# A change to a kernel

A Trainium2 kernel in raw Bass. Each change is traced through the code before it is run; then its result is given, and at the end why.

## The inputs

From the reference program:

~~~python
D_MODEL = 1024
BATCH = 1
SEQ = 256
DEPTH = 1
F32 = jnp.float32
RMS_EPS = 1e-6
N_ATTN_HEADS = 8
ATTN_HEAD_DIM = 64
ATTN_W = N_ATTN_HEADS * ATTN_HEAD_DIM
IDX_HEADS = 16
IDX_DIM = 32
IDX_Q = IDX_HEADS * IDX_DIM
TOPK_MAX = 256
Q_BLOCK = 64
N_BUCKETS = 32
MAX_DISTANCE = 128
RWKV_HEADS = 8
RWKV_HEAD = 64
RWKV_W = RWKV_HEADS * RWKV_HEAD
DECAY_LORA = 64
ICLR_LORA = 64
GATE_LORA = 128
RWKV_IN = 3 * RWKV_W + DECAY_LORA + ICLR_LORA + GATE_LORA
GN_EPS = 64e-5
RWKV_START = 3 * ATTN_W + IDX_Q + IDX_DIM + IDX_HEADS
N_IN = RWKV_START + RWKV_IN + 2 * D_MODEL
IN_SPLITS = (ATTN_W, 2 * ATTN_W, 3 * ATTN_W, 3 * ATTN_W + IDX_Q,
             3 * ATTN_W + IDX_Q + IDX_DIM, RWKV_START,
             RWKV_START + RWKV_IN, RWKV_START + RWKV_IN + D_MODEL)
RWKV_SPLITS = (RWKV_W, 2 * RWKV_W, 3 * RWKV_W, 3 * RWKV_W + DECAY_LORA,
               3 * RWKV_W + DECAY_LORA + ICLR_LORA)
N_EXPERTS = 64
N_GROUPS = 8
TOPK_GROUPS = 4
MOE_TOPK = 8
EXPERT_FF = 256
def setup_inputs(seed=0):
    out = dict(first_inputs(seed))
    for name, value in second_inputs(seed + 1).items():
        if name != "x":
            out[name + "_2"] = value
    return out
def setup_inputs(seed=0):
    import zlib
    import numpy as np
    out = dict(_drawn_inputs(seed))
    spreads = {}
    factors = {'k_k': 5.738,
     'k_a': 5.149,
     'lnx_g': 5.054,
     'lnx_b': 5.701,
     'ev_norm_2': 2.919,
     'diff_lq1_2': 8.0,
     'diff_subln_2': 5.138,
     'mla_g_cq_2': 8.0,
     'mla_g_ckv_2': 8.0,
     'od_norm_2': 6.136,
     'xa_norm_2': 8.0,
     'xa_mem_norm_2': 8.0,
     'final_norm_2': 2.819}
    for name, (base, spread) in spreads.items():
        noise = np.random.default_rng([zlib.crc32(name.encode()), seed]).standard_normal(out[name].shape)
        drawn = base * np.exp(spread * noise) if base else spread * noise
        out[name] = jnp.asarray(drawn.astype(out[name].dtype))
    for name, factor in factors.items():
        out[name] = (out[name] * factor).astype(out[name].dtype)
    return out
~~~

## The kernel

This version passes the check below. Parts that the changes do not touch are left out, as marked.

~~~python
import math
from contextlib import ExitStack
import numpy as np
import concourse.bass as bass
from concourse import mybir
F32 = mybir.dt.float32
FR = mybir.dt.float32r
I32 = mybir.dt.int32
ACT = mybir.ActivationFunctionType
ALU = mybir.AluOpType
AX = mybir.AxisListType
P = 128
S = 256
TT = S // P
D = 1024
DC = D // P
DH = 64
QH = 8
# ... lines 19 to 21 left out
C = 64
NC = S // C
NE = 64
FF = 256
EC = FF // P
CAP = 64
FIXED, WIDE, WHOLE, TWINS, UNITS = 4, 4, 28, 16, 46
NOVF = UNITS // 2
NBLK = FIXED + WIDE + WHOLE + TWINS + NOVF
GRP = 8
LEAD = GRP - FIXED
# ... lines 33 to 35 left out
BIG = 1.0e30
TAKEN = -3.0e38
DECAY = math.exp(-0.5)
# ... lines 39 to 44 stand in the diff
_at = 0
for _name, _rows in COLS:
    COL[_name] = _at
# ... lines 48 to 68 left out
BLOCKS = block_order()
# ... lines 70 to 75 left out
def first_rows():
    rows, n = [], 0
    for kind, i in BLOCKS:
# ... lines 79 to 106 left out
    for n, (kind, i) in enumerate(BLOCKS):
        for half in range(2):
# ... lines 109 to 134 left out
class Stage:
    def __init__(self, nc, name):
        self.nc, self.name = nc, name
        self.ctx = ExitStack()
# ... lines 139 to 148 left out
        for sem in self.sems:
# ... lines 150 to 152 left out
    def sbuf(self, name, shape, dtype=F32):
        return self.ctx.enter_context(self.nc.sbuf_tensor(f"{self.name}_{name}", shape, dtype))
    def sem(self, name):
        sem = self.ctx.enter_context(self.nc.semaphore(f"{self.name}_{name}"))
        self.sems.append(sem)
        return sem
    def block(self):
        return self.nc.Block()
class Chain:
    def __init__(self, eng, sem):
        self.eng, self.sem, self.n = eng, sem, 0
    def step(self, ins):
        self.n += 1
        ins.then_inc(self.sem, 1)
        self.eng.wait_ge(self.sem, self.n)
        return ins
class Weights:
    def __init__(self, nc, ctx):
        self.slots = ctx.enter_context(nc.sbuf_tensor("weight_ring", [P, RING, SLOT], F32))
        self.landed = [ctx.enter_context(nc.semaphore(f"weights_landed_{i}")) for i in range(RING)]
        self.filled = ctx.enter_context(nc.semaphore("banks_filled"))
        self.n_filled = 0
        self.done_at = {}
        self.items = []
        self.index = {}
        self.issued = 0
        self.chosen = self.chosen_ready = None
        self.chosen_seen = False
        self.held = self.expert = None
    def plan(self, stage, key, source, chunks, cols):
        self.index[key] = len(self.items)
        self.items.append((stage, source, chunks, cols))
    def view(self, key):
        n = self.index[key]
        _, _, chunks, cols = self.items[n]
# ... lines 188 to 191 left out
    def load(self, sp, n):
        _, source, chunks, cols = self.items[n]
        if n >= RING:
            sp.wait_ge(self.filled, self.done_at[n - RING])
        dst = self.slots[:, n % RING, 0:chunks * cols].rearrange("p (c n) -> p c n", c=chunks)
# ... lines 197 to 208 left out
class Hybrid:
    def __init__(self, nc, dram, out):
        self.nc, self.dram, self.out = nc, dram, out
        self.ctx = ExitStack()
        self.layer, self.scan, self.mixing, self.shifts = ExitStack(), ExitStack(), ExitStack(), ExitStack()
        self.psum = self.ctx.enter_context(nc.psum_tensor("psum", [P, 8, 512], F32))
        self.w = Weights(nc, self.ctx)
        self.fetched = [self.ctx.enter_context(nc.semaphore(f"rows_{i}_fetched")) for i in range(8)]
# ... lines 217 to 220 left out
    def plan_weights(self):
        d, w = self.dram, self.w
        def wide(stage, name, src, rows_by_chunk, c0, ncols, step=None):
            rows = src.shape[0]
            nk = rows // P
            step = step or SLOT // nk
            how = "(c p) n -> p c n" if rows_by_chunk else "(p c) n -> p c n"
            for i in range(0, ncols, step):
                n = min(step, ncols - i)
                w.plan(stage, (name, i // step), src.rearrange(how, p=P)[:, :, c0 + i:c0 + i + n], nk, n)
        z = d["w_in"][0]
        ada = d["ada_w"][0].rearrange("(p c) n -> p c n", p=P)
# ... lines 233 to 243 stand in the diff
        wide("z", "w_v", z, False, W_V, 512)
        wide("z", "w_iq", z, False, W_IQ, 512)
# ... lines 246 to 251 left out
        wide("moe", "sh_gate", d["sh_gate"][0], False, 0, FF)
        wide("moe", "sh_up", d["sh_up"][0], False, 0, FF)
        wide("moe", "sh_down", d["sh_down"][0], True, 0, D)
        def expert(s, h, name, how, chunks, cols):
            kind, i = BLOCKS[s]
# ... lines 257 to 284 left out
        for i in range(2):
            stage = f"layer{i}"
# ... lines 287 to 294 left out
    def weight_loads(self, block, name):
# ... lines 296 to 299 left out
        done = set(names[:names.index(name) + 1]) if name in names else self.finished
# ... lines 301 to 313 left out
    def products(self, name, units):
# ... lines 315 to 326 left out
        with Stage(nc, name) as st:
            filled, base = w.filled, w.n_filled
            drained = {"act": st.sem("drained_by_act"), "dve": st.sem("drained_by_dve")}
            steps = {"act": st.sem("act_steps"), "dve": st.sem("dve_steps")}
            n = {"act": 0, "dve": 0}
            done = {}
# ... lines 333 to 345 left out
            def halves(t, item):
                _, _, chunks, cols = w.items[w.index[items[item]]]
# ... lines 348 to 364 left out
            with nc.Block() as block:
# ... lines 366 to 388 left out
                def drains(eng, who):
                    chain = Chain(eng, steps[who])
                    upto = splits(eng, who)
                    if first_split < len(items):
                        for i, (a, b) in enumerate(parts):
                            if who == "act":
                                nc.scalar.activation(oh[:, a:b], operand[:, a:b], ACT.Copy).then_inc(op_high, 1)
# ... lines 396 to 400 left out
                    for i, u in enumerate(units):
                        upto(u["item"] + 1)
                        if u["engine"] == who:
                            eng.wait_ge(filled, base + i + 1)
                            if u["order"] > 1:
                                eng.wait_ge(drained[who], u["order"] - 1)
                            u["drain"](eng, self.psum[:, i % BANKS, :], chain).then_inc(drained[who], 1)
# ... lines 408 to 413 left out
    def start(self):
        nc, d, w, ps = self.nc, self.dram, self.w, self.psum
# ... lines 416 to 418 left out
        self.ident = K("identity", [P, P])
# ... lines 420 to 423 left out
        self.rwT = K("rwkv_out", [P, 4, S], self.mixing)
        self.blockones = K("head_block_ones", [P, P], self.mixing)
# ... lines 426 to 430 left out
        self.pair = K("pair_masks", [P, 2, C], self.scan, "right")
        self.restart = K("chunk_restart", [P, S], self.scan, "right")
# ... lines 433 to 438 stand in the diff
            c1, gain = st.sbuf("c_silu", [P, DC]), st.sbuf("gain", [P, DC])
            stat, sq = st.sbuf("stat", [P, 8]), st.sbuf("square", [P, TT, D])
            diag, factor = st.sbuf("diagonal", [P, TT, P]), st.sbuf("factor", [P, S])
            m4, cols = st.sbuf("modulation_rows", [P, 512]), st.sbuf("modulation_columns", [P, 2, DC])
            (c_landed, ident_landed, x_landed, gain_landed, bias_landed, strict_landed, rows_landed) = (st.sem(x) for x in (
                "c_landed", "identity_landed", "x_landed", "gain_landed", "bias_landed", "strict_landed", "rows_landed"))
            (silu, repeated, x_turned, rows_turned, rows_copied, half_sum, summed, rooted, diag_made, spread, m4_made, cols_turned, cols_made,
             steps, normed, act_done) = (st.sem(x) for x in (
# ... lines 447 to 459 left out
            base = w.n_filled
# ... lines 461 to 463 left out
            with nc.Block() as block:
                self.weight_loads(block, "mod1")
                @block.scalar
                def _(act):
                    act.dma_start(c1[:], d["c"][0].rearrange("(p c) -> p c", p=P)).then_inc(c_landed, 16)
                    act.dma_start(self.ident[:], d["c_ident"]).then_inc(ident_landed, 16)
                    for t in range(TT):
                        act.dma_start(self.x[:, t, :], d["x"][0, t * P:(t + 1) * P, :]).then_inc(x_landed, 16)
                    act.dma_start(self.brow[:], d["ada_b"][0].rearrange("(j n) -> j n", n=512)).then_inc(bias_landed, 16)
# ... lines 473 to 477 left out
                    nc.scalar.activation(sq[:, 1, :], self.x[:, 1, :], ACT.Square, accum_out=stat[:, 1:2]).then_inc(half_sum, 1)
# ... lines 479 to 481 left out
                    nc.scalar.activation(stat[:, 2:4], stat[:, 0:2], ACT.Sqrt).then_inc(rooted, 1)
                    for name, n in COLS:
                        src = d[name]
                        src = src[0] if name != "r_k" else src[0].rearrange("h e -> (h e)")
                        act.dma_start(rows[COL[name]:COL[name] + n, :], src.rearrange("(r p) -> r p", p=P)).then_inc(rows_landed, 16)
# ... lines 487 to 490 left out
                    for c in range(4, DC):
                        nc.scalar.activation(self.hT[:, c, :], self.hT[:, c, :], ACT.Identity, bias=cols[:, 0, c:c + 1],
                                             scale=cols[:, 1, c:c + 1]).then_inc(act_done, 1)
                    act.wait_ge(act_done, 4)
                @block.tensor
                def _(pe):
# ... lines 497 to 505 left out
                    for k in range(DC):
                        self.matvec(pe, ("mod1", k), 4, k)
                        if k == 4:
                            pe.wait_ge(diag_made, TT)
                            pe.wait_ge(strict_landed, 16)
# ... lines 511 to 523 stand in the diff
                @block.vector
                def _(dve):
                    v, ch = nc.vector, Chain(dve, steps)
                    dve.wait_ge(ident_landed, 16)
                    v.tensor_copy(self.pick[:], self.ident[0:12, 0:12].unsqueeze(2).to_broadcast([12, 12, 32])).then_inc(repeated, 1)
                    dve.wait_ge(silu, 1)
                    v.tensor_copy(self.c32[:], c1[:].unsqueeze(2).to_broadcast([P, DC, 32])).then_inc(repeated, 1)
# ... lines 531 to 537 left out
                    for t in range(TT):
                        v.tensor_scalar(diag[:, t, :], self.ident[:], stat[:, 2 + t:3 + t], None, ALU.mult).then_inc(diag_made, 1)
                    dve.wait_ge(spread, 1)
                    ch.step(v.tensor_copy(factor[:], ps[:, 5, 0:S]))
                    dve.wait_ge(x_turned, 1)
                    for b in range(4):
                        v.tensor_tensor(self.hT[:, 2 * b:2 * b + 2, :], ps[:, b, :].rearrange("p (c s) -> p c s", c=2),
                                        factor[:].unsqueeze(1).to_broadcast([P, 2, S]), ALU.mult).then_inc(normed, 1)
                    dve.wait_ge(normed, 4)
                    dve.wait_ge(w.filled, base + DC)
# ... lines 548 to 554 stand in the diff
                    for c in range(4):
                        ch.step(v.tensor_scalar(self.hT[:, c, :], self.hT[:, c, :], cols[:, 1, c:c + 1], cols[:, 0, c:c + 1],
                                                ALU.mult, ALU.add))
                    dve.wait_ge(rows_turned, 1)
                    v.tensor_copy(self.col[:], ps[:, 7, 0:NCOL]).then_inc(rows_copied, 1)
                    dve.wait_ge(rows_copied, 1)
    def matvec(self, pe, key, bank, k):
# ... lines 562 to 575 stand in the diff
        return self.col[p0:p1, at:at + 1]
    def count_unit(self, j, layer=0):
        w = self.w
        w.n_filled += 1
        w.done_at[w.index[(("xa_wkv", layer), j)]] = w.n_filled
        return w.n_filled
    def norm(self, name, x, dst, gain_dram, modulate=None, out_dram=None, tokens=None, normed=None, also=None):
        nc = self.nc
        with Stage(nc, name) as st:
            g = st.sbuf("gain", [P, D])
            y = st.sbuf("normed", [P, TT, D]) if normed is None else normed
            done = tokens if tokens is not None else y
            stat = st.sbuf("stat", [P, 8])
            landed, stored = st.sem("gain_landed"), st.sem("stored")
            half_sum, summed, rooted, ready, turned = (st.sem(s) for s in ("half_summed", "summed", "rooted", "ready", "turned"))
            drained, steps = {"act": st.sem("drained_by_act"), "dve": st.sem("drained_by_dve")}, st.sem("dve_steps")
            with nc.Block() as block:
                self.weight_loads(block, name)
                def drain(eng, who, copy):
                    for b in range(0 if who == "dve" else 1, 4, 2):
                        eng.wait_ge(turned, b + 1)
                        copy(dst[:, 2 * b:2 * b + 2, :],
                             self.psum[:, b, :].rearrange("p (c s) -> p c s", c=2)).then_inc(drained[who], 1)
                    eng.wait_ge(drained[who], 2)
                @block.scalar
                def _(act):
                    act.dma_start(g[:], gain_dram.partition_broadcast(P)).then_inc(landed, 16)
# ... lines 603 to 607 left out
                    nc.scalar.activation(stat[:, 2:4], stat[:, 0:2], ACT.Sqrt).then_inc(rooted, 1)
                    if out_dram is not None:
                        for t in range(TT):
                            act.wait_ge(ready, t + 1)
                            act.dma_start(out_dram[:, t, :], y[:, t, :]).then_inc(stored, 16)
# ... lines 613 to 651 left out
    def hold(self, bank, n):
        for _ in range(n):
            self.nc.tensor.matmul(self.psum[:, bank, 0:S], self.ident[:, :], self.strict[:, 0, :], start=True, stop=True)
    def norm_twice(self, loads, early):
        nc, ps, d = self.nc, self.psum, self.dram
        x, dst = self.x, self.hT
        with Stage(nc, "ev_norm") as st:
            g, gc, ge = st.sbuf("gain", [P, D]), st.sbuf("gain_columns", [P, DC]), st.sbuf("even_gain_columns", [P, DC])
            y, sq, stat = st.sbuf("gained", [P, TT, D]), st.sbuf("square", [P, D]), st.sbuf("stat", [P, 16])
# ... lines 661 to 733 left out
    def to_features(self, key, item_chunks, actT, nk, m0, dst, engine, first=True, last=True, func=None, cols=P):
# ... lines 735 to 745 left out
    def to_tokens(self, key, actT, nk, c0, ncols, dst, engine, first=True, last=True):
# ... lines 747 to 771 left out
        for nm, dst in (("w_q", self.qT), ("w_k", self.kT)):
# ... lines 773 to 779 left out
    def rwkv(self):
        nc = self.nc
        with ExitStack() as keep:
            def T(name, shape):
                return keep.enter_context(nc.sbuf_tensor("rw_" + name, shape, F32))
            SC = [P, 4, S]
            gate, bonus, A, R, V, yT = (T(n, SC) for n in ("gate", "bonus", "A", "R", "V", "yT"))
# ... lines 787 to 795 left out
    def rwkv_prepare(self, gate, bonus, A, B, K, R, V, t1, pend):
        nc, col, w, ps = self.nc, self.column, self.w, self.psum
        SC = [P, 4, S]
        N = len(ZR_ORDER)
        with Stage(nc, "rwprep") as st:
# ... lines 801 to 804 left out
            iclr, pp, pprev = bonus, cum, decay
            stay, keep_k = st.sbuf("one_less_mu", [P, 14]), st.sbuf("one_less_k_a", [P, 4])
            (op_high, op_low, high_made, low_made, scaled, shifted, steps, columns_made, inputs_made, lora_filled, norm_filled,
             bonus_filled, decay_made, iclr_made, k_factor_made, squares_made, norms_made, cum_made, before_made, powers_made,
             products_made, rows_copied) = (st.sem(x) for x in (
                 "operand_high_made", "operand_low_made", "weights_high_made", "weights_low_made", "units_scaled", "units_shifted",
                 "dve_steps", "columns_made", "lora_inputs_made", "lora_filled", "norms_filled", "bonus_filled", "decay_made",
# ... lines 812 to 823 stand in the diff
            def halves(buf, t):
                return buf[:, t % 2, :].rearrange("p (c n) -> p c n", c=DC)
            def two(bank):
                return ps[:, bank, :].rearrange("p (c s) -> p c s", c=2)
            def quarter(b0, c):
                return ps[:, b0 + c // 2, (c % 2) * S:(c % 2 + 1) * S]
            with nc.Block() as block:
                self.weight_loads(block, "mod2")
                @block.tensor
                def _(pe):
                    def unit(t):
                        if t >= 3:
                            pe.wait_ge(shifted, t - 2)
                        if t == 0:
                            w.arrived(pe, ("w_zr", ZR_ORDER[0]))
                            wv = w.view(("w_zr", ZR_ORDER[0]))
# ... lines 840 to 856 left out
                        mm.then_inc(lora_filled, 1)
                    def head_sums(b0, sem):
# ... lines 859 to 885 stand in the diff
                    def high(t):
                        w.arrived(act, ("w_zr", ZR_ORDER[t]))
                        if t >= 3:
                            act.wait_ge(w.filled, done[t - 2])
                        a.activation(halves(wh, t), w.view(("w_zr", ZR_ORDER[t])), ACT.Copy).then_inc(high_made, 1)
                    def scale(t):
                        act.wait_ge(w.filled, done[t])
# ... lines 893 to 897 left out
                    for lo, hi in parts:
                        a.activation(oh[:, lo:hi], self.hT[:, lo:hi], ACT.Copy).then_inc(op_high, 1)
# ... lines 900 to 941 left out
                    act.wait_ge(powers_made, 1)
                    a.activation(pp[:], cum[:], ACT.Exp, scale=-DECAY).then_inc(powers_made, 1)
# ... lines 944 to 950 stand in the diff
                def _(dve):
                    v, ch = nc.vector, Chain(dve, steps)
                    def low(t):
                        dve.wait_ge(high_made, t)
                        v.tensor_tensor(halves(wl, t), w.view(("w_zr", ZR_ORDER[t])), halves(wh, t).bitcast(F32),
# ... lines 956 to 1019 left out
    def rwkv_chunks(self, head, B, K, V, BK, pend, gate, bonus, yT):
        nc = self.nc
        W = QH * DH
        with Stage(nc, "rwchunk") as st:
# ... lines 1024 to 1028 left out
            filled, act_done, steps = st.sem("filled"), st.sem("act_done"), st.sem("dve_steps")
# ... lines 1030 to 1098 left out
            with ExitStack() as scope, nc.Block() as block:
# ... lines 1100 to 1102 left out
                def product(b, a, x, sem):
                    for h in range(QH):
                        for lo in (0, C):
                            rows = slice(lo, lo + C)
# ... lines 1107 to 1109 left out
                def _(pe):
                    for q in range(2):
                        pe.wait_ge(xt_made, q + 1)
                        for h in range(QH):
                            for lo in (0, C):
                                rows = slice(lo, lo + C)
# ... lines 1116 to 1133 left out
                def _(act):
                    for q in range(2):
                        act.wait_ge(x_turned, q + 1)
                        nc.scalar.activation(X[:, q, :], ps[:, 6 + q, :], ACT.Copy).then_inc(x_made, 1)
                    for k in range(K_ALL):
# ... lines 1139 to 1141 left out
                        nc.scalar.activation(t1[k % 2], ps[:, k % 2, :], ACT.Copy).then_inc(t1_done, 1)
                @block.vector
                def _(dve):
# ... lines 1145 to 1148 left out
                    for q in range(2):
                        ch.step(v.tensor_tensor(by_head(XT[:, q, :]), by_head(LT[:, q, :]), mask(0), ALU.mult))
                        v.tensor_tensor(by_head(XT[:, q, :]), by_head(XT[:, q, :]),
                                        eye[:].unsqueeze(1).to_broadcast([P, QH, C]), ALU.add).then_inc(xt_made, 1)
# ... lines 1153 to 1169 left out
                        v.tensor_tensor(XT[:, q, :], XT[:, q, :], ps[:, 4 + q, :], ALU.add).then_inc(xtdone, 1)
                    dve.wait_ge(xtdone, K_ALL)
            with Stage(nc, "rwseq") as s2:
# ... lines 1173 to 1178 stand in the diff
                    def _(pe):
                        low = lambda n: C * (n % 2)
                        def of(t, i, n):
                            return t[low(n):low(n) + C, i, n // 2, :]
                        def out(n, kind, h):
                            lo, at, i = low(n), h % 2 * DH, h // 2 * DH
                            if kind == 0:
# ... lines 1186 to 1192 left out
                        def free(n, kind):
# ... lines 1194 to 1197 left out
                            for i in range(QH):
                                h = i if kind else i % 4 * 2 + i // 4
                                a, x = ((H(of(pairs, 0, n), place(h)), value(n, h)), None,
                                        (H(of(tok, 1, n), h), value(n, h)), (value(n, h), H(of(pairs, 2, n), place(h))))[kind]
                                mm = nc.tensor.matmul(out(n, kind, h), a, x, start=(h < 2), stop=False, skip_group_check=True)
                            mm.then_inc(free_parts, 1)
                        for kind in (0, 2, 3):
                            free(0, kind)
# ... lines 1206 to 1212 stand in the diff
                                mm = nc.tensor.matmul(out(n, 0, h), head(0, h, t0, t1_), S_(h), start=False, stop=True, skip_group_check=True)
                            mm.then_inc(pe_done, 1)
                            for h in range(QH):
# ... lines 1216 to 1222 stand in the diff
                                                      H(rhs[lo:lo + C, :], i), start=True, stop=True)
                            mm.then_inc(pe_done, 1)
# ... lines 1225 to 1227 left out
                            for h in range(QH):
                                mm = nc.tensor.matmul(out(n, 2, h), H(of(tok, 0, n), h), H(sa[lo:lo + C, :], place(h)), start=False,
                                                      stop=True, skip_group_check=True)
# ... lines 1231 to 1238 left out
                    def _(dve):
                        v = nc.vector
                        v.memset(state[:], 0.0).then_inc(dve_d, 1)
                        for n in range(NC):
# ... lines 1243 to 1251 left out
                            v.tensor_tensor(sv, sv, pend[:, :, n:n + 1].to_broadcast([P, 4, DH]), ALU.mult).then_inc(dve_d, 1)
                        dve.wait_ge(dve_d, 4 * NC + 1)
                    @block.scalar
                    def _(act):
                        for n in range(NC):
                            act.wait_ge(pe_done, 4 * n + 4)
                            nc.scalar.activation(yT[:, :, n * C:(n + 1) * C], by_head(ps[:, 6 + n % 2, 0:256]),
                                                 ACT.Copy).then_inc(act_d, 1)
                        act.wait_ge(act_d, NC)
        self.scan.close()
# ... lines 1262 to 1342 stand in the diff
        with Stage(nc, name) as st:
            logit = st.sbuf("logits", [P, 2, ns * TT, S])
# ... lines 1345 to 1347 left out
            scored, maxed, exped, normed, turned, copied, valued, stored = (st.sem(x) for x in (
                "scored", "maxed", "exped", "normed", "turned", "copied", "valued", "stored"))
            steps = st.sem("dve_steps")
            with nc.Block() as block:
                self.weight_loads(block, name)
                @block.tensor
                def _(pe):
                    for i in range(-1, n + 2):
# ... lines 1356 to 1363 left out
                        if 1 <= i <= n:
# ... lines 1365 to 1367 left out
                            else:
                                if i >= 4:
                                    pe.wait_ge(stored, i - 3)
# ... lines 1371 to 1443 left out
    def sparse_attention(self):
        nc, ps = self.nc, self.psum
        L = lambda n, s: self.keep(n, s, self.mixing)
        self.attnT = L("attn_out", [P, 4, S])
        rows = nc.dram_tensor("bias_rows", [QH, 2 * S], F32).ap()
        with Stage(nc, "dsa_keep") as keep:
            bias = keep.sbuf("bias", [P, QH, TT, S])
            with Stage(nc, "dsa") as st:
# ... lines 1452 to 1455 left out
                brow = st.sbuf("bias_row", [QH, 2 * S])
                vals, vout, stored, landed = st.sem("bias_values"), st.sem("bias_out"), st.sem("stored"), st.sem("landed")
                dots, drained, steps = st.sem("dots"), st.sem("drained"), st.sem("steps")
                w, gates = self.w, [("w_ga", i, self.ga) for i in range(4)] + [("w_gr", i, self.gr) for i in range(4)]
                base = w.n_filled
# ... lines 1461 to 1464 left out
                with nc.Block() as block:
                    self.weight_loads(block, "dsa")
                    @block.tensor
                    def _(pe):
# ... lines 1469 to 1481 left out
                        for g, (name, i, _) in enumerate(gates):
                            pe.wait_ge(drained, 8 + g + 1)
                            w.arrived(pe, (name, i))
                            wv = w.view((name, i))
# ... lines 1486 to 1491 left out
                    def _(act):
                        act.wait_ge(vout, 1)
                        act.dma_start(rows, brow[:]).then_inc(stored, 16)
                        act.wait_ge(stored, 16)
                        for h in range(QH):
                            src = bass.AP(tensor=rows.tensor, offset=h * 2 * S, ap=[[1, P], [P, TT], [1, S]])
                            act.dma_start(shifted[:, h], src).then_inc(landed, 16)
                        act.wait_ge(landed, 16 * QH)
                        for g, (_, i, dst) in enumerate(gates):
                            act.wait_ge(w.filled, base + g + 1)
                            nc.scalar.activation(dst[:, 2 * i:2 * i + 2, :], ps[:, g, :].rearrange("p (c s) -> p c s", c=2),
                                                 ACT.Sigmoid).then_inc(gated, 1)
                        act.wait_ge(gated, len(gates))
# ... lines 1505 to 1510 stand in the diff
                        for t in range(TT):
                            for b in range(8):
# ... lines 1513 to 1515 left out
                                w = self.iw[:, t, h0:h0 + 5:4].unsqueeze(2).to_broadcast([P, 2, S])
# ... lines 1517 to 1566 left out
    def residual(self, name, key, srcT, nk, c0, gate=None):
# ... lines 1568 to 1584 left out
    def moe(self):
        nc, ps, w, d = self.nc, self.psum, self.w, self.dram
# ... lines 1587 to 1590 left out
        with Stage(nc, "moe") as st:
# ... lines 1592 to 1605 left out
            NGRP, COLS = group(NBLK - 1) + 1, 2 * NBLK
            pos, posT = st.sbuf("place", [P, TT, NE]), st.sbuf("place_T", [NE, S])
            tab = [table[:, j * COLS:(j + 1) * COLS] for j in range(3)] + [table[:, 3 * COLS:]]
            order, cols, over = st.sbuf("order_key", [NE, NE]), st.sbuf("expert_columns", [NE, 12]), st.sbuf("over", [NE, NE])
# ... lines 1610 to 1614 left out
            chosen = st.sbuf("chosen_experts", [1, 2 * COLS], I32)
# ... lines 1616 to 1627 left out
            rows = nc.dram_tensor("expert_rows", [NBLK * CAP, D], F32).ap()
# ... lines 1629 to 1643 left out
            stored = [st.sem(f"block_out_{i}_stored") for i in range(3)]
            fetched = self.fetched
            w.chosen, w.chosen_ready = chosen, chosen_made
            base = w.n_filled
# ... lines 1648 to 1658 left out
            for s in range(NBLK):
                kind, last = BLOCKS[s][0], s + 1 if BLOCKS[s][0] == "wide" else s
# ... lines 1661 to 1682 left out
            def weights_of(name, s, h):
                kind = BLOCKS[s][0]
# ... lines 1685 to 1704 left out
            with nc.Block() as block:
                self.weight_loads(block, "moe")
                @block.tensor
                def _(pe):
                    for j, name in enumerate(("sh_gate", "sh_up")):
                        w.arrived(pe, (name, 0))
                        wv = w.view((name, 0))
# ... lines 1712 to 1727 left out
                    wv = w.view(("sh_down", 0))
# ... lines 1729 to 2125 left out
    def memory_unit(self, pe, j, bank, layer=0):
        nc, w, ps = self.nc, self.w, self.psum
        key = (("xa_wkv", layer), j)
        w.arrived(pe, key)
        wv = w.view(key)
# ... lines 2131 to 2139 left out
        dst = self.mkT[:, 2 * j:2 * j + 2, :] if j < 4 else self.mv[:, :, (j - 4) * 256:(j - 3) * 256]
# ... lines 2141 to 2152 left out
    def unit(self, key, groups, dst, src_view, engine, first=True, last=True, scale=None, func=None):
# ... lines 2154 to 2162 left out
        lo, hi = slice(0, 32), slice(32, 64)
# ... lines 2164 to 2179 left out
        nc, ps, d = self.nc, self.psum, self.dram
# ... lines 2181 to 2386 left out
        nc, ps = self.nc, self.psum
# ... lines 2388 to 2501 left out
        nc, ps, w, d = self.nc, self.psum, self.w, self.dram
        last, NG, scale = i == 1, 16, 256 ** -0.5
# ... lines 2504 to 2509 left out
        base = w.n_filled
        for t, key in enumerate(keys):
            w.done_at[w.index[key]] = base + t + 1
        w.n_filled = base + len(keys)
# ... lines 2514 to 2522 left out
        N = S + TT
        two = lambda bank: bank.rearrange("p (c s) -> p c s", c=2)
# ... lines 2525 to 3010 left out
~~~

## The check

Each version is built for the chip and then run in the instruction-level simulator with its race detector on. The run must end, and the outputs must be finite and agree with the reference within bounds. A version can fail by a data race, a semaphore race, a deadlock, NaN or inf, wrong values, a read of memory that it has not written, or a refusal by the build. The simulator fills memory that was never written with NaN and refuses most reads of bytes that still belong to an earlier tile. The race detector takes semaphore waits and drains, with what follows from them, as order. Queue order serves between TensorE's matmuls and transposes, except in the row-tile case below; on another engine it does not order a compute instruction's write after an earlier compute instruction's read, whatever the distance. It also counts as data races, when nothing orders them, two engines on one PSUM bank and 32-partition quadrant, reads included; two matmuls from different row tiles of one tiling mode into one bank and quadrant; and two Pool instructions in which different Q7 cores both read or both write the same 16 partitions, the cores being counted from each operand's start partition. A wait on an engine's compute instruction covers its earlier compute instructions. Most reads of SBUF or PSUM bytes last written under another tensor's name are refused, padding included.

## Change 1, to the kernel above

~~~diff
--- before.py
+++ after.py
@@ -39,6 +39,8 @@
 W_Q, W_K, W_V, W_IQ, W_IK, W_IW = 0, 512, 1024, 1536, 2048, 2080
 W_ZR, W_GA, W_GR = 2096, 3888, 4912
 ZR_ORDER = (6, 2, 3, 0, 1, 4, 5)
+PREP_ORDER = (("zr", 0), ("zr", 1), ("mod", 0), ("zr", 2), ("mod", 1), ("zr", 3), ("mod", 2), ("mod", 3), ("zr", 4),
+              ("mod", 4), ("zr", 5), ("mod", 5), ("mod", 6), ("zr", 6), ("mod", 7))
 COLS = (("tshift_mu", 14), ("decay_w0", 4), ("iclr_a0", 4), ("k_k", 4), ("k_a", 4), ("r_k", 4),
         ("lnx_g", 4), ("lnx_b", 4), ("diff_subln_2", 1), ("mla_g_cq_2", 2), ("mla_g_ckv_2", 1))
 COL = {}
@@ -233,11 +235,17 @@
         for k in range(DC):
             w.plan("mod1", ("mod1", k), ada[:, k:k + 1, 0:2 * D], 1, 2 * D)
         zr = z.rearrange("(p c) n -> p c n", p=P)
-        for i in ZR_ORDER:
-            w.plan("zr", ("w_zr", i), zr[:, :, W_ZR + i * FF:W_ZR + (i + 1) * FF], DC, FF)
-        for k in range(2 * DC):
+        def modulation(stage, k):
             c0 = 2 * D * (1 + k // DC)
-            w.plan("mod2" if k < DC else "rwnorm", ("mod2", k), ada[:, k % DC:k % DC + 1, c0:c0 + 2 * D], 1, 2 * D)
+            w.plan(stage, ("mod2", k), ada[:, k % DC:k % DC + 1, c0:c0 + 2 * D], 1, 2 * D)
+        for kind, n in PREP_ORDER:
+            if kind == "zr":
+                c0 = W_ZR + ZR_ORDER[n] * FF
+                w.plan("mod2", ("w_zr", ZR_ORDER[n]), zr[:, :, c0:c0 + FF], DC, FF)
+            else:
+                modulation("mod2", n)
+        for k in range(DC, 2 * DC):
+            modulation("rwseq", k)
         wide("z", "w_ikw", z, False, W_IK, 48)
         wide("z", "w_q", z, False, W_Q, 512)
         wide("z", "w_k", z, False, W_K, 512)
@@ -433,6 +441,7 @@
         self.c32 = K("c_repeated", [P, DC, 32], self.mixing)
         self.brow = K("modulation_bias", [12, 512], self.mixing)
         self.pick = K("bias_choice", [12, 12, 32], self.mixing)
+        self.mod_landed = self.ctx.enter_context(nc.semaphore("modulation_landed"))
         self.later_landed = self.ctx.enter_context(nc.semaphore("later_constants_landed"))
         with Stage(nc, "start") as st:
             rows = st.sbuf("param_rows", [NCOL, P])
@@ -511,13 +520,10 @@
                             nc.tensor.matmul(ps[:, 5, 0:S], ones, diag[:].rearrange("p t q -> p (t q)"), start=True,
                                              stop=True).then_inc(spread, 1)
                     pe.wait_ge(m4_made, 1)
-                    for v in range(2):
+                    for c in range(DC):
                         for half in range(2):
-                            j = 2 * v + half
-                            for c in range(DC):
-                                mm = nc.tensor.matmul(ps[half * DH:(half + 1) * DH, 6, v * DC + c:v * DC + c + 1],
-                                                      m4[:, bass.DynSlice(c, DH, DC)], self.ident[:, 32 * j:32 * j + 1],
-                                                      start=True, stop=True)
+                            mm = nc.tensor.matmul(ps[half * DH:(half + 1) * DH, 6, 4 * c:4 * c + 4],
+                                                  m4[:, bass.DynSlice(c, DH, DC)], self.ident[:, 0:P:32], start=True, stop=True)
                     mm.then_inc(cols_turned, 1)
                     pe.wait_ge(rows_landed, 16 * len(COLS))
                     nc.tensor.transpose(ps[:, 7, 0:NCOL], rows[:, :], self.ident[0:NCOL, 0:NCOL]).then_inc(rows_turned, 1)
@@ -548,7 +554,10 @@
                     v.tensor_copy(m4[:], ps[:, 4, :]).then_inc(m4_made, 1)
                     dve.wait_ge(gain_landed, 16)
                     dve.wait_ge(cols_turned, 1)
-                    ch.step(v.tensor_copy(cols[:].rearrange("p v c -> p (v c)"), ps[:, 6, 0:2 * DC]))
+                    for half in range(2):
+                        lo = half * DH
+                        ch.step(v.tensor_copy(cols[lo:lo + DH].rearrange("p v c -> p c v"),
+                                              ps[lo:lo + DH, 6, 0:4 * DC].rearrange("p (c v h) -> p c v h", c=DC, h=2)[:, :, :, half]))
                     v.scalar_tensor_tensor(out=cols[:, 1, :], in0=cols[:, 1, :], scalar=1.0, in1=gain[:], op0=ALU.add,
                                            op1=ALU.mult).then_inc(cols_made, 1)
                     dve.wait_ge(cols_made, 1)
@@ -562,14 +571,14 @@
         nc, w = self.nc, self.w
         w.arrived(pe, key)
         wv = w.view(key)
-        for j in range(4):
-            mm = nc.tensor.matmul(self.psum[32 * j:32 * j + 32, bank, :], self.c32[:, k, :], wv[:, 0, j * 512:(j + 1) * 512],
-                                  start=(k == 0), stop=False, skip_group_check=True)
-        if k == DC - 1:
+        if k % DC == 0:
             part = 0 if key[0] == "mod1" else 1 + key[1] // DC
             for j in range(4):
-                mm = nc.tensor.matmul(self.psum[32 * j:32 * j + 32, bank, :], self.pick[:, 4 * part + j, :], self.brow[:, :],
-                                      start=False, stop=True, skip_group_check=True)
+                nc.tensor.matmul(self.psum[32 * j:32 * j + 32, bank, :], self.pick[:, 4 * part + j, :], self.brow[:, :],
+                                 start=True, stop=False, skip_group_check=True)
+        for j in range(4):
+            mm = nc.tensor.matmul(self.psum[32 * j:32 * j + 32, bank, :], self.c32[:, k % DC, :], wv[:, 0, j * 512:(j + 1) * 512],
+                                  start=False, stop=(k % DC == DC - 1), skip_group_check=True)
         mm.then_inc(w.filled, 1)
     def column(self, name, i=0, p0=0, p1=P):
         at = COL[name] + i
@@ -812,12 +821,10 @@
                  "iclr_made", "k_factor_made", "squares_made", "norms_made", "cum_made", "before_made", "powers_made",
                  "bonus_products_made", "modulation_rows_copied"))
             base = w.n_filled
-            done = [base + t + 1 for t in range(N)]
-            for t, i in enumerate(ZR_ORDER):
-                w.done_at[w.index[("w_zr", i)]] = done[t]
-            for k in range(DC):
-                w.done_at[w.index[("mod2", k)]] = base + N + k + 1
-            w.n_filled = base + N + DC
+            done = [base + PREP_ORDER.index(("zr", t)) + 1 for t in range(N)]
+            for n, (kind, i) in enumerate(PREP_ORDER):
+                w.done_at[w.index[("w_zr", ZR_ORDER[i]) if kind == "zr" else ("mod2", i)]] = base + n + 1
+            w.n_filled = base + len(PREP_ORDER)
             dst = {6: small[:, 0:2, :], 2: kr[:, 0:2, :], 3: kr[:, 2:4, :], 0: R[:, 0:2, :], 1: R[:, 2:4, :],
                    4: V[:, 0:2, :], 5: V[:, 2:4, :]}
             parts = [(0, DC // 2), (DC // 2, DC)]
@@ -859,27 +866,34 @@
                         for c in range(4):
                             mm = nc.tensor.matmul(quarter(b0, c), self.blockones[:, :], t1[:, c, :], start=True, stop=True)
                         mm.then_inc(sem, 1)
+                    def modulation(*ks):
+                        for k in ks:
+                            self.matvec(pe, ("mod2", k), 7, k)
                     unit(0)
                     unit(1)
                     pe.wait_ge(self.later_landed, 16 * self.n_later)
                     pe.wait_ge(inputs_made, 2)
                     lora(0, DH, 0, 0, 3)
+                    modulation(0)
                     unit(2)
                     lora(DH, P, 512, 0, 5)
+                    modulation(1)
                     pe.wait_ge(decay_made, 1)
                     lora(0, P, 1024, 1, 3)
                     unit(3)
+                    modulation(2, 3)
                     pe.wait_ge(iclr_made, 1)
                     pe.wait_ge(squares_made, 1)
                     head_sums(5, norm_filled)
                     unit(4)
+                    modulation(4)
                     unit(5)
+                    modulation(5, 6)
                     unit(6)
+                    modulation(7)
                     pe.wait_ge(products_made, 1)
                     pe.wait_ge(k_factor_made, 2)
                     head_sums(3, bonus_filled)
-                    for k in range(DC):
-                        self.matvec(pe, ("mod2", k), 7, k)
                 @block.scalar
                 def _(act):
                     a = nc.scalar
@@ -944,7 +958,7 @@
                     a.activation(pprev[:], decay[:], ACT.Exp, scale=-DECAY).then_inc(powers_made, 1)
                     scale(5)
                     scale(6)
-                    act.wait_ge(w.filled, base + N + DC)
+                    act.wait_ge(w.filled, base + len(PREP_ORDER))
                     a.activation(self.mod_rows[:, 0, :], ps[:, 7, :], ACT.Copy).then_inc(rows_copied, 1)
                     act.wait_ge(rows_copied, 1)
                 @block.vector
@@ -1173,6 +1187,10 @@
                 state, rhs, sa = s2.sbuf("state", [P, 4 * DH]), s2.sbuf("rhs", [P, W]), s2.sbuf("sa", [P, W])
                 pe_done, dve_d, act_d = s2.sem("pe_done"), s2.sem("dve_done"), s2.sem("act_done")
                 free_parts, state_part = s2.sem("free_parts"), s2.sem("state_part")
+                w, base = self.w, self.w.n_filled
+                for k in range(DC):
+                    w.done_at[w.index[("mod2", DC + k)]] = base + k + 1
+                w.n_filled = base + DC
                 with nc.Block() as block:
                     self.weight_loads(block, "rwseq")
                     @block.tensor
@@ -1206,7 +1224,7 @@
                         for n in range(NC):
                             t0, t1_ = n * C, (n + 1) * C
                             lo = low(n)
-                            self.hold(3, 1)
+                            self.matvec(pe, ("mod2", DC + 2 * n), 3, DC + 2 * n)
                             pe.wait_ge(dve_d, 4 * n + 1)
                             pe.wait_ge(free_parts, 3 * n + 3)
                             for h in range(QH):
@@ -1216,7 +1234,7 @@
                                 mm = nc.tensor.matmul(out(n, 3, h), S_(h), head(3, h, t0, t1_), start=False, stop=False,
                                                       skip_group_check=True)
                             mm.then_inc(state_part, 1)
-                            self.hold(3, 1)
+                            self.matvec(pe, ("mod2", DC + 2 * n + 1), 3, DC + 2 * n + 1)
                             pe.wait_ge(dve_d, 4 * n + 2)
                             for i in range(QH):
                                 mm = nc.tensor.matmul(H(ps[lo:lo + C, 2, :], i), H(XT[lo:lo + C, n // 2, :], i),
@@ -1262,81 +1280,87 @@
         self.g2 = self.keep("gate_2", [P, D], self.layer, "right")
         self.mod = self.keep("modulation_2", [P, 3 * D], self.shifts, "right")
         with Stage(nc, "rwgn") as s2:
-            mean, sq = s2.sbuf("mean", [P, 4, S]), s2.sbuf("sq", [P, 4, S])
-            choose = s2.sbuf("row_choice", [P, 4, P])
-            chosen, widened, kept = s2.sem("choice_made"), s2.sem("rows_widened"), s2.sem("rows_kept")
+            sq, rest = s2.sbuf("sq", [P, 4, S]), s2.sbuf("rest", [P, 4, S])
+            warm = s2.sbuf("warm", [P, 1])
+            root, spread = s2.sbuf("root", [P, S]), s2.sbuf("head_choice", [P, 2, DH])
+            rows = nc.dram_tensor("modulation_rows", [2, 4, 512], F32).ap()
+            (mean_filled, var_filled, spread_filled, squared, chosen, var_made, rooted, inverted, steps, stored) = (
+                s2.sem(x) for x in ("means_filled", "variances_filled", "inverse_spread", "squared", "choice_made", "variance_made",
+                                    "rooted", "inverted", "dve_steps", "rows_stored"))
             ps, w = self.psum, self.w
-            row_copied, base = s2.sem("second_row_copied"), w.n_filled
-            for k in range(DC):
-                w.done_at[w.index[("mod2", DC + k)]] = base + k + 1
-            w.n_filled = base + DC
+            INVERSE = (0, 1, 6, 7)
+            row_copied = s2.sem("second_row_copied")
+            def two(bank):
+                return ps[:, bank, :].rearrange("p (c s) -> p c s", c=2)
             with nc.Block() as block:
                 self.weight_loads(block, "rwnorm")
-                pe2, dve2, act2, st2 = s2.sem("pe2"), s2.sem("dve2"), s2.sem("act2"), s2.sem("steps2")
                 @block.tensor
                 def _(pe):
                     for c in range(4):
                         mm = nc.tensor.matmul(ps[:, c // 2, (c % 2) * S:(c % 2 + 1) * S], self.blockones[:, :], yT[:, c, :],
                                               start=True, stop=True)
-                    mm.then_inc(pe2, 1)
-                    def widen(i):
-                        if i >= 4:
-                            pe.wait_ge(kept, i - 3)
-                        nc.tensor.matmul(ps[:, 4 + i % 4, :], choose[:, i % 4, :], self.mod_rows[:, i // 4, :], start=True,
-                                         stop=True).then_inc(widened, 1)
-                    pe.wait_ge(chosen, 1)
-                    for i in range(4):
-                        widen(i)
-                    pe.wait_ge(dve2, 1)
+                    mm.then_inc(mean_filled, 1)
+                    self.hold(5, 4)
+                    pe.wait_ge(squared, 1)
                     for c in range(4):
-                        mm = nc.tensor.matmul(ps[:, 2 + c // 2, (c % 2) * S:(c % 2 + 1) * S], self.blockones[:, :], sq[:, c, :],
+                        mm = nc.tensor.matmul(ps[32 * c:32 * c + 32, 2, 0:S], self.blockones[:, 0:P:4], sq[:, c, :],
                                               start=True, stop=True)
-                    mm.then_inc(pe2, 1)
-                    for k in range(DC):
-                        self.matvec(pe, ("mod2", DC + k), 0, k)
-                    pe.wait_ge(row_copied, 1)
-                    for i in range(4, 8):
-                        widen(i)
+                    mm.then_inc(var_filled, 1)
+                    self.hold(5, 12)
+                    pe.wait_ge(chosen, 4)
+                    pe.wait_ge(inverted, 1)
+                    for c in range(4):
+                        lo = 32 * c
+                        mm = nc.tensor.matmul(ps[:, INVERSE[c], 0:S],
+                                              spread[lo:lo + 32].rearrange("p u m -> p (u m)"), root[lo:lo + 32, :],
+                                              start=True, stop=True)
+                    mm.then_inc(spread_filled, 1)
                 @block.vector
                 def _(dve):
-                    v, ch = nc.vector, Chain(dve, st2)
-                    dve.wait_ge(pe2, 1)
+                    v, ch = nc.vector, Chain(dve, steps)
+                    dve.wait_ge(mean_filled, 1)
                     for b in range(2):
-                        ch.step(v.scalar_tensor_tensor(out=yT[:, 2 * b:2 * b + 2, :].rearrange("p c s -> p (c s)"),
-                                                       in0=ps[:, b, :], scalar=-1.0 / DH,
-                                                       in1=yT[:, 2 * b:2 * b + 2, :].rearrange("p c s -> p (c s)"),
-                                                       op0=ALU.mult, op1=ALU.add))
-                    v.tensor_tensor(sq[:], yT[:], yT[:], ALU.mult).then_inc(dve2, 1)
-                    dve.wait_ge(pe2, 2)
-                    for b in range(2):
-                        last = v.tensor_scalar(mean[:, 2 * b:2 * b + 2, :].rearrange("p c s -> p (c s)"), ps[:, 2 + b, :],
-                                               1.0 / DH, 64e-5, ALU.mult, ALU.add)
-                        ch.step(last) if b == 0 else last.then_inc(dve2, 1)
-                    dve.wait_ge(act2, 1)
-                    ch.step(v.reciprocal(mean[:], mean[:]))
-                    ch.step(v.tensor_tensor(yT[:], yT[:], mean[:], ALU.mult))
+                        last = v.scalar_tensor_tensor(out=yT[:, 2 * b:2 * b + 2, :], in0=two(b), scalar=-1.0 / DH,
+                                                      in1=yT[:, 2 * b:2 * b + 2, :], op0=ALU.mult, op1=ALU.add)
+                    ch.step(last)
+                    v.tensor_tensor(sq[:], yT[:], yT[:], ALU.mult).then_inc(squared, 1)
+                    dve.wait_ge(squared, 1)
+                    ch.step(v.tensor_tensor(yT[:], yT[:], gate[:], ALU.mult))
+                    dve.wait_ge(var_filled, 1)
+                    v.tensor_scalar(root[:], ps[:, 2, 0:S], 1.0 / DH, 64e-5, ALU.mult, ALU.add).then_inc(var_made, 1)
+                    for c in range(2):
+                        v.scalar_tensor_tensor(out=rest[:, c, :], in0=bonus[:, c, :], scalar=self.column("lnx_b", c), in1=gate[:, c, :],
+                                               op0=ALU.add, op1=ALU.mult).then_inc(steps, 1)
+                    dve.wait_ge(rooted, 1)
+                    v.reciprocal(root[:], root[:]).then_inc(inverted, 1)
+                    for c in range(2, 4):
+                        v.scalar_tensor_tensor(out=rest[:, c, :], in0=bonus[:, c, :], scalar=self.column("lnx_b", c), in1=gate[:, c, :],
+                                               op0=ALU.add, op1=ALU.mult).then_inc(steps, 1)
+                    dve.wait_ge(spread_filled, 1)
                     for c in range(4):
-                        ch.step(v.tensor_scalar(yT[:, c, :], yT[:, c, :], self.column("lnx_g", c), self.column("lnx_b", c),
-                                                ALU.mult, ALU.add))
-                    ch.step(v.tensor_tensor(yT[:], yT[:], bonus[:], ALU.add))
-                    ch.step(v.tensor_tensor(self.rwT[:], yT[:], gate[:], ALU.mult))
+                        v.scalar_tensor_tensor(out=yT[:, c, :], in0=yT[:, c, :], scalar=self.column("lnx_g", c),
+                                               in1=ps[:, INVERSE[c], 0:S], op0=ALU.mult,
+                                               op1=ALU.mult).then_inc(steps, 1)
+                    dve.wait_ge(steps, ch.n + 8)
+                    v.tensor_tensor(self.rwT[:], yT[:], rest[:], ALU.add).then_inc(steps, 1)
+                    dve.wait_ge(steps, ch.n + 9)
                 @block.scalar
                 def _(act):
-                    nc.scalar.activation(choose[:], self.ident[:, 0:P:32].unsqueeze(2).to_broadcast([P, 4, P]),
-                                         ACT.Copy).then_inc(chosen, 1)
-                    def keep_row(i):
-                        act.wait_ge(widened, i + 1)
-                        dst = self.mod[:, i * 512:(i + 1) * 512] if i < 6 else self.g2[:, (i - 6) * 512:(i - 5) * 512]
-                        nc.scalar.activation(dst, ps[:, 4 + i % 4, :], ACT.Copy).then_inc(kept, 1)
-                    for i in range(4):
-                        keep_row(i)
-                    act.wait_ge(dve2, 2)
-                    nc.scalar.activation(mean[:], mean[:], ACT.Sqrt).then_inc(act2, 1)
-                    act.wait_ge(w.filled, base + DC)
-                    nc.scalar.activation(self.mod_rows[:, 1, :], ps[:, 0, :], ACT.Copy).then_inc(row_copied, 1)
-                    for i in range(4, 8):
-                        keep_row(i)
-                    act.wait_ge(kept, 8)
+                    act.dma_start(rows[0], self.mod_rows[0:P:32, 0, :]).then_inc(stored, 16)
+                    nc.scalar.activation(warm[:], self.ident[:, 0:1], ACT.Sqrt)
+                    for c in range(4):
+                        lo = 32 * c
+                        nc.scalar.activation(spread[lo:lo + 32], self.ident[lo:lo + 32, lo:lo + 32:16].unsqueeze(2).to_broadcast([32, 2, DH]),
+                                             ACT.Copy).then_inc(chosen, 1)
+                    act.wait_ge(var_made, 1)
+                    nc.scalar.activation(root[:], root[:], ACT.Sqrt).then_inc(rooted, 1)
+                    nc.scalar.activation(self.mod_rows[:, 1, :], ps[:, 3, :], ACT.Copy).then_inc(row_copied, 1)
+                    act.wait_ge(row_copied, 1)
+                    act.dma_start(rows[1], self.mod_rows[0:P:32, 1, :]).then_inc(stored, 16)
+                    act.wait_ge(stored, 32)
+                    flat = rows.rearrange("a j n -> (a j n)")
+                    act.dma_start(self.mod[:], flat[0:3 * D].partition_broadcast(P)).then_inc(self.mod_landed, 16)
+                    act.dma_start(self.g2[:], flat[3 * D:4 * D].partition_broadcast(P)).then_inc(self.mod_landed, 16)
     def attend(self, name, units, scale, ns=1, neg_lam=None):
         nc, ps = self.nc, self.psum
         n = len(units)
@@ -1505,6 +1529,7 @@
                     @block.vector
                     def _(dve):
                         v, ch = nc.vector, Chain(dve, steps)
+                        dve.wait_ge(self.mod_landed, 32)
                         dve.wait_ge(vals, 1)
                         v.tensor_copy(brow[:], ps[0:QH, 0, :]).then_inc(vout, 1)
                         ch.step(v.tensor_scalar(msk[:], self.causal[:], -1.0, BIG, ALU.add, ALU.mult))
~~~

### Trace

1. The hunks in order.
- `PREP_ORDER`: 15 entries, 7 `zr` and 8 `mod`, interleaved.
- `plan_weights`: the ring plan follows `PREP_ORDER` under stage "mod2"; `mod2` items 8..15 move to stage "rwseq".
- `start`: new semaphore `mod_landed`.
- `start`, PE: 16 matmuls into bank 6, columns `4c:4c+4`, moving operand `ident[:, 0:P:32]`.
- `start`, DVE: two copies, one per partition half, from bank 6 to `cols`.
- `matvec`: the bias matmuls come first with `start=True`; index `k % DC`.
- `rwkv_prepare`: `done`, `done_at` and `n_filled` come from `PREP_ORDER`; matvecs into bank 7 sit between the units; ACT waits for `base + 15`.
- `rwseq`: `hold(3, 1)` becomes a matvec into bank 3; 8 more counts on `filled`.
- `rwgn`: rewritten with `sq`, `rest`, `warm`, `root`, `spread`, DRAM `modulation_rows`, banks 0, 1, 2, 3, 5, 6, 7.
- `dsa`: DVE waits for `mod_landed >= 32`.

2. Columns in `start`. Quadrant j of `m4` holds modulation columns 512j..512j+511. The output is `ps[half*64+m, 6, 4c+j] = m4[32j, c+8m]`. The copy views a column as 4c+2v+h and takes `h = half`, so j = 2v+half, the old index. For c=7, half=1, v=1: column 31, row 96 of `m4`, landing in `cols[64:128, 1, 7]`. Each matmul is a single start/stop group, and `start` clears bits, not data, so earlier columns survive. The reads follow `dve.wait_ge(cols_turned, 1)`, which the last matmul raises. Both copies go through `ch.step`, so the following `scalar_tensor_tensor` is ordered.

3. `matvec`. At k%8=0 four bias matmuls open quadrants 0..3 of the bank, each with `start=True` on its own quadrant. The Trainium skill, "PSUM — Partial Sum Buffer", states that groups in different quadrants of one bank are independent. `part` is 0 for mod1, 1 for key 0, and 1+8//8=2 for key 8. Is there a row-tile conflict? The bias matmuls contract 12 partitions from partition 0 and the weight matmuls 128 from partition 0, so both start in the same row tile. Are `pick` and `brow` ready at k=0 of mod1? The PE waits in lines 497 to 505 are left out; `repeated` counts `pick` before `c32`, but the PE's wait on `bias_landed` is not printed. This stays open.

4. Counts in `rwkv_prepare`. The PE order is unit0, unit1, mod0, unit2, mod1, unit3, mod2, mod3, unit4, mod4, unit5, mod5, mod6, unit6, mod7, which matches `PREP_ORDER`. `done` = base+1, 2, 4, 6, 9, 11, 14; the final count is base+15, met by mod7. `high(t)` waits for `done[t-2]`: t=3 needs base+2, t=6 needs base+9, both raised by units issued earlier than unit t. Bank 7 stays open across loras in banks 3 to 6 and head sums at 5, 6. The banks of `unit` are left out; the wait `shifted, t - 2` points to three rotating banks. ACT reads bank 7 after base+15, while the PE writes banks 3 and 4. Ring deadlock: a load n waits for `done_at[n - RING]`, and consumption order equals plan order. `RING` is left out, so whether `high(t)` can reach an item early is not computable.

5. `rwseq`. n=0 gives keys 8, 9; n=3 gives 14, 15, and 15%8=7 sets `stop`. Counts run base+1..base+8 in order. Does anything else use bank 3? The old `hold(3, 1)` overwrote `ps[:, 3, 0:S]` there with `start=True`, so no live data of the scan sat in it; the printed users are banks 2, 6 and 7. In `rwgn` the PE writes banks 0, 1, 2, 5, 6, 7 and never 3, so the ACT copy of `ps[:, 3, :]` meets no writer. Its order after the matvecs rests on the block end between stages; the removed wait `w.filled, base + DC` has no replacement. It also follows `var_made`, which follows `var_filled`, a later PE instruction, and that chain covers the matvecs.

6. Variance. `blockones[:, 0:P:4]` gives 32 columns: m<16 selects columns 0..60 (head 0), m≥16 selects columns 64..124 (head 1). Quadrant c of bank 2 holds chunk c. All 128 partitions of `ps[:, 2, 0:S]` are written before `var_filled`. `spread[lo+k, u, :]` is `ident[lo+k, lo+16u]`, so output partition 64u+m takes `root[lo+16u]`: head u of chunk c. The four spread matmuls are row tiles 0, 32, 64, 96 and go to banks 0, 1, 6, 7, all different. Banks 0 and 1 were read by DVE before `squared`, which the PE waits for. `hold(5, …)` touches only bank 5. The arithmetic: (y·gate)·g·inv + (bonus+b)·gate equals the old ((y·inv·g+b)+bonus)·gate.

7. The DVE stream in `rwgn`, neighbour by neighbour.
- The two mean subtractions touch disjoint halves of `yT`; `ch.step(last)` (steps=1) covers both before `sq`.
- `yT *= gate` writes after the read by `sq`; `dve.wait_ge(squared, 1)` orders it. Steps=2, `ch.n`=2.
- `root` is written after `var_filled`, rooted by ACT after `var_made`, inverted after `rooted`, and read by the PE after `inverted`. ACT's read of `root` is covered by `rooted`.
- The four `rest` instructions raise steps to 6 and the four `yT` scalings to 10. `ch.n + 8` = 10 covers them all, and `ch.n + 9` = 11 covers `rwT`. All increments come from one engine, so each value has one meaning.
- Each scaling has one PSUM input; the column scalar is a pointer in SBUF. They follow `spread_filled`, raised by the last matmul; the Trainium skill, "TensorE: Matmul & The Clock Gate", states that matmuls complete in program order.
- DVE on bank 2 and ACT on bank 3 are different banks.

8. The ACT stream and DMAs. `warm` takes the square root of 0 or 1, which is finite, and has no reader. `spread` copies start at partitions 0, 32, 64, 96 on both sides; `chosen` reaches 4. `rows[0]` reads `mod_rows[0:P:32, 0, :]`, written in `rwprep`. A partition step of 32 in dim 0 of a DMA source: the Trainium skill, "DMA: Bandwidth & Descriptors", says the partition comes from dim 0 and warns only about later dims; whether the builder accepts the step is not shown. `rows[1]` follows `row_copied`. The two stores share `stored`, and the wait is for the full 32. The flat layout is 8 rows of 512: rows 0..5 fill `mod`, rows 6 and 7 fill `g2`, as `keep_row` did.

9. The last two DMAs are in flight when the block ends. `mod_landed` lives in `self.ctx`, so the stage does not clear it. `mod` and `g2` are kept tensors, and their source is DRAM, so no freed buffer is read. Are the destination bytes free of earlier readers? They are allocated after `self.scan.close()`, and the last scan readers finished in an earlier block. The first wait is in `dsa` on DVE, for the full 32. The readers of `mod` (`norm` with `modulate`, `residual` with `gate`) and those of `g2` come after `dsa` by their role; their call order is left out.

10. Weighing. No printed line gives a certain fault. Open points are the PE's wait on `bias_landed` at k=0 of mod1, the ring depth, the banks of `unit`, the call order of the readers of `mod` and `g2`, and stage names in `weight_loads`, which rest on lines left out, and the partition-stepped DMA source, which rests on the builder. The riskiest new access in the printed code is the DMA into `mod` and `g2` that outlives its stage, closed by `dve.wait_ge(self.mod_landed, 32)`. The version is expected to pass; if it fails, a data race is the likeliest form.

Verdict before the run: it passes the check (chance of passing: 66 in 100).

### Result

The version passed the check. It also gave the right result on a Trainium2 chip.

## Why change 1 passed

A near version failed with a data race:

~~~text
PsumBankConflict: PSUM bank conflict (core 0): PE WRITE(psum) and the earlier PE WRITE(psum) both use PSUM bank 0, partitions 0-31, and nothing orders them: the earlier instruction is PE instruction #1379 and engine PE is only synchronized with PE instructions through #1366. PSUM collision: two Tensor Engine matmuls from different row tiles (stationary operands at SBUF partitions 0 and 32, tiling mode 32x128) write the same PSUM bank quadrant (partitions 0-127 and 0-127) without ordering. The PE array runs different row tiles of one tiling mode concurrently; on trn2 this is NRT error 1004 (PSUM_COLLISION) at 4 or more fp32 columns per matmul and silently wrong sums at 1-2 columns.
[cut]
~~~

From that version to this one:

~~~diff
--- before.py
+++ after.py
@@ -1289,4 +1289,5 @@
                                     "rooted", "inverted", "dve_steps", "rows_stored"))
             ps, w = self.psum, self.w
+            INVERSE = (0, 1, 6, 7)
             row_copied = s2.sem("second_row_copied")
             def two(bank):
@@ -1311,5 +1312,5 @@
                     for c in range(4):
                         lo = 32 * c
-                        mm = nc.tensor.matmul(ps[:, c // 2, (c % 2) * S:(c % 2 + 1) * S],
+                        mm = nc.tensor.matmul(ps[:, INVERSE[c], 0:S],
                                               spread[lo:lo + 32].rearrange("p u m -> p (u m)"), root[lo:lo + 32, :],
                                               start=True, stop=True)
@@ -1339,5 +1340,5 @@
                     for c in range(4):
                         v.scalar_tensor_tensor(out=yT[:, c, :], in0=yT[:, c, :], scalar=self.column("lnx_g", c),
-                                               in1=ps[:, c // 2, (c % 2) * S:(c % 2 + 1) * S], op0=ALU.mult,
+                                               in1=ps[:, INVERSE[c], 0:S], op0=ALU.mult,
                                                op1=ALU.mult).then_inc(steps, 1)
                     dve.wait_ge(steps, ch.n + 8)
~~~

The riskiest place is the final spread in `rwgn`: four back-to-back matmuls whose operands `spread[lo:lo + 32]` and `root[lo:lo + 32, :]` start at partitions 0, 32, 64 and 96. Each is a different row tile, each writes all 128 output partitions, and no wait stands between them. The deciding rule is in the message, and the failed run bears it out: different row tiles of one tiling mode run concurrently and must not write one bank and quadrant unordered, even at disjoint columns.

`INVERSE = (0, 1, 6, 7)` keeps it right, since `ps[:, INVERSE[c], 0:S]` gives each row tile its own bank. The near version wrote `ps[:, c // 2, (c % 2) * S:(c % 2 + 1) * S]`, so c=0 and c=1 shared bank 0. These match the pair in the message, which names bank 0, stationary operands at partitions 0 and 32, and tiling mode 32x128. At 256 columns per matmul the message's rule gives error 1004 on trn2; no run of that version on a chip is shown.

The same packed index stands in the passing mean matmuls, where `self.blockones[:, :]` starts at partition 0 for every c, so queue order serves. The DVE read moved to `ps[:, INVERSE[c], 0:S]` with the write, behind `spread_filled`.

The trace in hindsight. Step 6 decided it: row tiles 0, 32, 64, 96 into banks 0, 1, 6, 7. Steps 3, 4, 5, 8 and 9 rested partly on left-out lines or builder behaviour: the PE wait on `bias_landed`, `RING` and the banks of `unit`, the banks of `out`, the source `mod_rows[0:P:32, 0, :]`, and the call order of the readers of `mod` and `g2`. The pass settles these for the check, and the chip run gave the right result. Step 10 ranked the DMA into `mod` and `g2` as riskiest; the near version's fault lay in the spread matmuls instead.

To carry over. When a change adds consecutive matmuls whose operands start at different 32-partition offsets, list the bank and quadrants each one writes. Different row tiles of one tiling mode need different banks or quadrants, or a wait or an explicit drain; disjoint columns of one bank do not separate them.
